# Rescheduling the block-inverse tail of the RWKV-7 chunk recurrence across VectorE, ScalarE and TensorE

A Trainium2 kernel in raw Bass, reviewed for correctness before it was run.

## The reference

~~~python
import math
import jax, jax.numpy as jnp
from jax import lax
import numpy as np
D_MODEL = 1024
BATCH = 1
SEQ = 512
DEPTH = 2
CHUNK = 64
N_META = 16
D_FF = 2816
N_BRANCH = 3
BRANCH_W = 512
RW_HEADS = 8
RW_HEAD = 64
RW_LORA_W = 64
RW_LORA_A = 64
RW_LORA_G = 128
RW_COLS = 3 * BRANCH_W + RW_LORA_W + RW_LORA_A + RW_LORA_G
RW_GN_EPS = 64e-5
ML_HEADS = 4
ML_HEAD = 128
ML_CONV = 4
ML_CHUNK = 64
ML_COLS = 4 * BRANCH_W + 2 * ML_HEADS
DSA_HEADS = 8
DSA_HEAD = 64
DSA_LATENT = 128
IDX_HEADS = 8
IDX_HEAD = 64
TOPK_MAX = 256
QBLOCK = 128
DSA_COLS = BRANCH_W + DSA_LATENT + IDX_HEADS * IDX_HEAD + IDX_HEAD + IDX_HEADS
GATE_COLS = N_BRANCH * D_MODEL
N_IN = RW_COLS + ML_COLS + DSA_COLS + GATE_COLS
NORM_EPS = 1e-6
kernel_name = "hybrid_rwkv7_mlstm_dsa_macaron_encoder"
def _split(x, sizes):
    return jnp.split(x, np.cumsum(sizes)[:-1].tolist(), axis=-1)
def _chunk_ids(t_len):
    pos = jnp.arange(t_len)
    return jnp.where(pos < N_META, 0, 1 + (pos - N_META) // CHUNK)
def _rms_norm(x, g):
    xf = x.astype(jnp.float32)
    y = xf * lax.rsqrt(jnp.mean(xf * xf, axis=-1, keepdims=True) + NORM_EPS)
    return (y * g.astype(jnp.float32)).astype(x.dtype)
def _swiglu(x, w_in, w_out):
    gate, up = jnp.split(x @ w_in, 2, axis=-1)
    return (jax.nn.silu(gate) * up) @ w_out
def _causal_dwconv(x, w, b):
    k_w, c = w.shape
    y = lax.conv_general_dilated(x, w[:, None, :].astype(x.dtype), window_strides=(1,),
                                 padding=[(k_w - 1, 0)], dimension_numbers=("NWC", "WIO", "NWC"),
                                 feature_group_count=c)
    return y + b
def _rwkv7_scan(r, w, k, v, kh, a):
    b, _, h, n = r.shape
    def step(s, xs):
        r_t, w_t, k_t, v_t, kh_t, a_t = xs
        sk = jnp.einsum("bhvk,bhk->bhv", s, kh_t)
        s = (s * w_t[:, :, None, :] - sk[..., None] * (a_t * kh_t)[:, :, None, :]
             + v_t[..., None] * k_t[:, :, None, :])
        return s, jnp.einsum("bhvk,bhk->bhv", s, r_t)
    xs = tuple(jnp.moveaxis(t, 1, 0) for t in (r, w, k, v, kh, a))
    _, y = lax.scan(step, jnp.zeros((b, h, n, n), jnp.float32), xs)
    return jnp.moveaxis(y, 0, 1)
def _rwkv7_mixer(p, mu, w0, w_up, a0, a_up, g_up, k_k, k_a, r_k, gn_gain, gn_bias):
    bsz, t_len, _ = p.shape
    f32 = jnp.float32
    prev = jnp.pad(p, ((0, 0), (1, 0), (0, 0)))[:, :-1]
    p = p + (prev - p) * mu
    r, k, v, w_lo, a_lo, g_lo = _split(p, (BRANCH_W, BRANCH_W, BRANCH_W, RW_LORA_W, RW_LORA_A, RW_LORA_G))
    d = (w0 + jnp.tanh(w_lo) @ w_up).astype(f32)
    decay = jnp.exp(-math.exp(-0.5) * jax.nn.sigmoid(d))
    a = jax.nn.sigmoid(a0 + a_lo @ a_up)
    gate = jax.nn.sigmoid(g_lo) @ g_up
    def heads(t):
        return t.astype(f32).reshape(bsz, t_len, RW_HEADS, RW_HEAD)
    kappa = heads(k * k_k)
    kh = kappa / jnp.maximum(jnp.sqrt(jnp.sum(kappa * kappa, axis=-1, keepdims=True)), 1e-12)
    k = k * (1.0 + (a - 1.0) * k_a)
    r_h, k_h, v_h, a_h = heads(r), heads(k), heads(v), heads(a)
    w_h = decay.reshape(bsz, t_len, RW_HEADS, RW_HEAD)
    y = _rwkv7_scan(r_h, w_h, k_h, v_h, kh, a_h)
    mean = jnp.mean(y, axis=-1, keepdims=True)
    var = jnp.mean((y - mean) ** 2, axis=-1, keepdims=True)
    y = (y - mean) * lax.rsqrt(var + RW_GN_EPS)
    y = y * gn_gain.astype(f32).reshape(RW_HEADS, RW_HEAD) + gn_bias.astype(f32).reshape(RW_HEADS, RW_HEAD)
    y = y + jnp.sum(r_h * k_h * r_k.astype(f32), axis=-1, keepdims=True) * v_h
    return (y.reshape(bsz, t_len, BRANCH_W) * gate.astype(f32)).astype(p.dtype)
def _mlstm_mixer(p, conv_w, conv_b, i_bias, f_bias, norm_gain):
    bsz, t_len, _ = p.shape
    f32 = jnp.float32
    qk, v, o, ig, fg = _split(p, (2 * BRANCH_W, BRANCH_W, BRANCH_W, ML_HEADS, ML_HEADS))
    qk = jax.nn.silu(_causal_dwconv(qk, conv_w, conv_b))
    q, k = jnp.split(qk, 2, axis=-1)
    nc = -(-t_len // ML_CHUNK)
    pad = nc * ML_CHUNK - t_len
    def to_chunks(t):
        t = jnp.pad(t.astype(f32), [(0, 0), (0, pad)] + [(0, 0)] * (t.ndim - 2))
        t = t.reshape((bsz, nc, ML_CHUNK) + t.shape[2:])
        return jnp.transpose(t, (1, 0, 3, 2) + tuple(range(4, t.ndim)))
    hd = (bsz, t_len, ML_HEADS, ML_HEAD)
    q_c = to_chunks(q.reshape(hd))
    k_c = to_chunks(k.reshape(hd)) * ML_HEAD ** -0.5
    v_c = to_chunks(v.reshape(hd))
    ig_c = to_chunks(ig + i_bias)
    lf_c = jax.nn.log_sigmoid(to_chunks(fg + f_bias))
    tril = jnp.tril(jnp.ones((ML_CHUNK, ML_CHUNK), bool))
    def step(carry, xs):
        c_st, n_st, m_st = carry
        q_t, k_t, v_t, i_t, lf_t = xs
        b = jnp.cumsum(lf_t, axis=-1)
        g_tot = b[..., -1]
        log_d = jnp.where(tril, b[..., :, None] - b[..., None, :] + i_t[..., None, :], -jnp.inf)
        m_j = jnp.maximum(b + m_st[..., None], jnp.max(log_d, axis=-1))
        s = jnp.einsum("bhjd,bhsd->bhjs", q_t, k_t) * jnp.exp(log_d - m_j[..., None])
        inter = jnp.exp(b + m_st[..., None] - m_j)
        num = jnp.einsum("bhjs,bhsd->bhjd", s, v_t) + inter[..., None] * jnp.einsum("bhvk,bhjk->bhjv", c_st, q_t)
        den = jnp.sum(s, axis=-1) + inter * jnp.einsum("bhk,bhjk->bhj", n_st, q_t)
        h = num / jnp.maximum(jnp.abs(den), jnp.exp(-m_j))[..., None]
        w_log = g_tot[..., None] - b + i_t
        m_new = jnp.maximum(g_tot + m_st, jnp.max(w_log, axis=-1))
        wgt = jnp.exp(w_log - m_new[..., None])
        dec = jnp.exp(g_tot + m_st - m_new)
        c_st = dec[..., None, None] * c_st + jnp.einsum("bhsv,bhsk->bhvk", wgt[..., None] * v_t, k_t)
        n_st = dec[..., None] * n_st + jnp.einsum("bhs,bhsk->bhk", wgt, k_t)
        return (c_st, n_st, m_new), h
    init = (jnp.zeros((bsz, ML_HEADS, ML_HEAD, ML_HEAD), f32),
            jnp.zeros((bsz, ML_HEADS, ML_HEAD), f32),
            jnp.zeros((bsz, ML_HEADS), f32))
    _, h = lax.scan(step, init, (q_c, k_c, v_c, ig_c, lf_c))
    h = jnp.transpose(h, (1, 0, 3, 2, 4)).reshape(bsz, nc * ML_CHUNK, ML_HEADS, ML_HEAD)[:, :t_len]
    h = h * lax.rsqrt(jnp.mean(h * h, axis=-1, keepdims=True) + NORM_EPS)
    h = h.reshape(bsz, t_len, BRANCH_W) * norm_gain.astype(f32)
    return (jax.nn.sigmoid(o.astype(f32)) * h).astype(p.dtype)
def _dsa_mixer(p, kv_norm, w_uk, w_uv, top_k):
    bsz, t_len, _ = p.shape
    f32 = jnp.float32
    q, c_kv, q_idx, k_idx, w_idx = _split(p, (BRANCH_W, DSA_LATENT, IDX_HEADS * IDX_HEAD, IDX_HEAD, IDX_HEADS))
    c_kv = _rms_norm(c_kv, kv_norm)
    q = q.reshape(bsz, t_len, DSA_HEADS, DSA_HEAD)
    q_lat = jnp.einsum("bthd,hdc->bthc", q, w_uk) * DSA_HEAD ** -0.5
    q_idx = q_idx.reshape(bsz, t_len, IDX_HEADS, IDX_HEAD)
    w_idx = w_idx * (IDX_HEADS * IDX_HEAD) ** -0.5
    cid = _chunk_ids(t_len)
    nb = -(-t_len // QBLOCK)
    pad = nb * QBLOCK - t_len
    def blocks(t):
        t = jnp.pad(t, [(0, 0), (0, pad)] + [(0, 0)] * (t.ndim - 2))
        return jnp.moveaxis(t.reshape((bsz, nb, QBLOCK) + t.shape[2:]), 1, 0)
    q_cid = jnp.pad(cid, (0, pad), mode="edge").reshape(nb, QBLOCK)
    def attend(args):
        ql, qi, wi, qc = args
        s = jnp.einsum("bqhd,bkd->bqhk", qi, k_idx)
        score = jnp.einsum("bqhk,bqh->bqk", jax.nn.relu(s), wi).astype(f32)
        allowed = cid[None, :] <= qc[:, None]
        score = jnp.where(allowed[None], score, -jnp.inf)
        top_s, top_i = lax.top_k(score, top_k)
        valid = jnp.isfinite(top_s)
        kv = jax.vmap(lambda c, i: c[i])(c_kv, top_i)
        logits = jnp.einsum("bqhc,bqkc->bqhk", ql, kv).astype(f32)
        logits = jnp.where(valid[:, :, None, :], logits, -jnp.inf)
        prob = jax.nn.softmax(logits, axis=-1).astype(kv.dtype)
        return jnp.einsum("bqhk,bqkc->bqhc", prob, kv)
    o = lax.map(attend, (blocks(q_lat), blocks(q_idx), blocks(w_idx), q_cid))
    o = jnp.moveaxis(o, 0, 1).reshape(bsz, nb * QBLOCK, DSA_HEADS, DSA_LATENT)[:, :t_len]
    y = jnp.einsum("bthc,hcd->bthd", o, w_uv)
    return y.reshape(bsz, t_len, BRANCH_W)
def setup_inputs(seed: int = 0) -> dict:
    key = jax.random.key(seed)
    ks = iter(jax.random.split(key, 32))
    f32 = jnp.float32
    def nrm(shape, scale):
        return jax.random.normal(next(ks), shape, f32) * scale
    return {
        "x": nrm((BATCH, SEQ, D_MODEL), 1.0),
        "meta_tokens": nrm((N_META, D_MODEL), 1.0),
        "norm_gain": 1.0 + nrm((DEPTH, 6, D_MODEL), 0.02),
        "ffn_w_in": nrm((DEPTH, 2, D_MODEL, 2 * D_FF), D_MODEL ** -0.5),
        "ffn_w_out": nrm((DEPTH, 2, D_FF, D_MODEL), D_FF ** -0.5),
        "w_in": nrm((DEPTH, D_MODEL, N_IN), D_MODEL ** -0.5),
        "rw_mu": jax.random.uniform(next(ks), (DEPTH, RW_COLS), f32),
        "rw_w0": jnp.linspace(-6.5, -1.5, BRANCH_W, dtype=f32) + nrm((DEPTH, BRANCH_W), 0.1),
        "rw_w_up": nrm((DEPTH, RW_LORA_W, BRANCH_W), RW_LORA_W ** -0.5),
        "rw_a0": nrm((DEPTH, BRANCH_W), 0.1),
        "rw_a_up": nrm((DEPTH, RW_LORA_A, BRANCH_W), RW_LORA_A ** -0.5),
        "rw_g_up": nrm((DEPTH, RW_LORA_G, BRANCH_W), RW_LORA_G ** -0.5),
        "rw_k_k": 0.85 + nrm((DEPTH, BRANCH_W), 0.02),
        "rw_k_a": 1.0 + nrm((DEPTH, BRANCH_W), 0.02),
        "rw_r_k": nrm((DEPTH, RW_HEADS, RW_HEAD), 0.1),
        "rw_gn_gain": 1.0 + nrm((DEPTH, BRANCH_W), 0.02),
        "rw_gn_bias": nrm((DEPTH, BRANCH_W), 0.02),
        "ml_conv_w": nrm((DEPTH, ML_CONV, 2 * BRANCH_W), ML_CONV ** -0.5),
        "ml_conv_b": nrm((DEPTH, 2 * BRANCH_W), 0.02),
        "ml_i_bias": nrm((DEPTH, ML_HEADS), 0.1),
        "ml_f_bias": jnp.linspace(3.0, 6.0, ML_HEADS, dtype=f32) + nrm((DEPTH, ML_HEADS), 0.1),
        "ml_norm_gain": 1.0 + nrm((DEPTH, BRANCH_W), 0.02),
        "dsa_kv_norm": 1.0 + nrm((DEPTH, DSA_LATENT), 0.02),
        "dsa_w_uk": nrm((DEPTH, DSA_HEADS, DSA_HEAD, DSA_LATENT), DSA_HEAD ** -0.5),
        "dsa_w_uv": nrm((DEPTH, DSA_HEADS, DSA_LATENT, DSA_HEAD), DSA_LATENT ** -0.5),
        "w_branch": nrm((DEPTH, N_BRANCH, BRANCH_W, D_MODEL), BRANCH_W ** -0.5),
        "w_out": nrm((DEPTH, D_MODEL, D_MODEL), D_MODEL ** -0.5),
    }
def reference(x, meta_tokens, norm_gain, ffn_w_in, ffn_w_out, w_in, rw_mu, rw_w0, rw_w_up, rw_a0,
              rw_a_up, rw_g_up, rw_k_k, rw_k_a, rw_r_k, rw_gn_gain, rw_gn_bias, ml_conv_w, ml_conv_b,
              ml_i_bias, ml_f_bias, ml_norm_gain, dsa_kv_norm, dsa_w_uk, dsa_w_uv, w_branch, w_out):
    bsz, seq, d = x.shape
    top_k = min(TOPK_MAX, seq // 4)
    h = jnp.concatenate([jnp.broadcast_to(meta_tokens.astype(x.dtype)[None], (bsz, N_META, d)), x], axis=1)
    t_len = seq + N_META
    for l in range(DEPTH):
        g = norm_gain[l]
        h = h + 0.5 * _rms_norm(_swiglu(_rms_norm(h, g[0]), ffn_w_in[l, 0], ffn_w_out[l, 0]), g[1])
        u = _rms_norm(h, g[2])
        p_rw, p_ml, p_dsa, p_gate = _split(u @ w_in[l], (RW_COLS, ML_COLS, DSA_COLS, GATE_COLS))
        y_rw = _rwkv7_mixer(p_rw, rw_mu[l], rw_w0[l], rw_w_up[l], rw_a0[l], rw_a_up[l], rw_g_up[l],
                            rw_k_k[l], rw_k_a[l], rw_r_k[l], rw_gn_gain[l], rw_gn_bias[l])
        y_ml = _mlstm_mixer(p_ml, ml_conv_w[l], ml_conv_b[l], ml_i_bias[l], ml_f_bias[l], ml_norm_gain[l])
        y_dsa = _dsa_mixer(p_dsa, dsa_kv_norm[l], dsa_w_uk[l], dsa_w_uv[l], top_k)
        branches = jnp.stack([y_rw, y_ml, y_dsa], axis=2)
        proj = jnp.einsum("btgc,gcd->btgd", branches, w_branch[l])
        gates = jax.nn.sigmoid(p_gate.reshape(bsz, t_len, N_BRANCH, d))
        mixed = jnp.sum(gates * proj, axis=2) @ w_out[l]
        h = h + _rms_norm(mixed, g[3])
        h = h + 0.5 * _rms_norm(_swiglu(_rms_norm(h, g[4]), ffn_w_in[l, 1], ffn_w_out[l, 1]), g[5])
    return h[:, N_META:]
_drawn_inputs = setup_inputs
def setup_inputs(seed=0):
    import zlib
    import numpy as np
    out = dict(_drawn_inputs(seed))
    spreads = {}
    factors = {'rw_k_k': 3.073,
     'rw_gn_gain': 2.938,
     'ml_conv_b': 2.812,
     'ml_i_bias': 64.0,
     'ml_norm_gain': 2.836,
     'dsa_kv_norm': 3.766}
    for name, (base, spread) in spreads.items():
        noise = np.random.default_rng([zlib.crc32(name.encode()), seed]).standard_normal(out[name].shape)
        drawn = base * np.exp(spread * noise) if base else spread * noise
        out[name] = __import__('jax').numpy.asarray(drawn.astype(out[name].dtype))
    for name, factor in factors.items():
        out[name] = (out[name] * factor).astype(out[name].dtype)
    return out
~~~

## The kernel before

This version passed the check below.

Parts that the change does not touch are left out, as marked.

~~~python
import math
from contextlib import ExitStack
import numpy as np
import concourse.bass as bass
from concourse import mybir
F32 = mybir.dt.float32
F32R = mybir.dt.float32r
ALU = mybir.AluOpType
ACT = mybir.ActivationFunctionType
AX = mybir.AxisListType.X
ds = bass.ds
P = 128
D_MODEL, SEQ, N_META, DEPTH, D_FF = 1024, 512, 16, 2, 2816
T = SEQ + N_META
H2 = T // 2
KD = D_MODEL // P
KF = D_FF // P
BW = 512
RW_COLS, ML_COLS = 1792, 2056
C_IG = RW_COLS + 2048
C_DSA = RW_COLS + ML_COLS
C_KIDX = C_DSA + BW + P + 512
C_GATE = C_KIDX + 64 + 8
N_IN = C_GATE + 3 * D_MODEL
EPS = 1e-6
GN_EPS = 64e-5
CH = 16
GC = 3
NC = T // CH
NG = T // (CH * GC)
TOPK = 128
FILL, TAKEN, NEG = -3.0e38, -3.3e38, -1.0e30
DECAY = -math.exp(-0.5)
G_NORM, G_CONVW, G_CONVB, G_MU, G_W0, G_A0, G_KK, G_KA, G_RK, G_GG, G_GB, G_MLN, G_KVN = (
    0, 48, 80, 88, 102, 106, 110, 114, 118, 122, 126, 130, 134)
G_END = 135
T_R, T_K, T_V, T_WA, T_G = 0, 4, 8, 12, 13
T_MQ, T_MK, T_MV, T_MO = 14, 18, 22, 26
T_DQ, T_CKV, T_QI = 30, 34, 35
NPROJ = 39
QT = [(0, N_META)] + [(N_META + P * j, P) for j in range(SEQ // P)]
ST_ = [(s, min(P, T - s)) for s in range(0, T, P)]
# ... lines 43 to 56 left out
def build_program(nc, x, meta_tokens, norm_gain, ffn_w_in, ffn_w_out, w_in, rw_mu, rw_w0, rw_w_up,
# ... lines 58 to 61 left out
    with ctx:
        sems, names, named, signals = [], {}, {}, []
        def sem(name):
            s = ctx.enter_context(nc.semaphore(name))
# ... lines 66 to 73 left out
        def sb(stack, name, shape, dt=F32, side="left"):
            names[name] = names.get(name, 0) + 1
            return stack.enter_context(nc.sbuf_tensor(f"{name}_{names[name]}", shape, dt, side=side))
        PS = ctx.enter_context(nc.psum_tensor("PS", [P, 8, 512], F32))
# ... lines 78 to 229 left out
        class Lead:
# ... lines 231 to 283 left out
            def tensor_post(self, pe):
                self.column_sums(ssq[:, 2], True, False)
                self.column_sums(ssq[:, 1], False, True).then_inc(S("summed"), 1)
                self.occupy(pe, 4)
                self.spread_out(pe, 0)
# ... lines 289 to 349 left out
        def phase_post_norm(st):
            lead = Lead(st, None, None, (4, 6, 0), False)
            with nc.Block() as block:
                @block.scalar
# ... lines 354 to 385 left out
        def phase_ffn(hh, hl, l, which, pre, gain):
            with ExitStack() as st:
                R = 4
                W, WH, WL = (sb(st, n, [P, R, 4, P], dt) for n, dt in (("W", F32), ("W_high", F32R), ("W_low", F32R)))
# ... lines 390 to 393 left out
                NI = KF // 2
                NIN = 2 * 2 * KF
                PARTS = tuple((k0, min(4, KF - k0)) for k0 in range(0, KF, 4))
                NOUT = len(PARTS) * KD
# ... lines 398 to 401 left out
                with nc.Block() as block:
                    @block.sync
                    def _(sp):
                        def load(n, r, src):
                            sp.wait_ge(S("split"), n + 1)
                            sp.sem_inc(S("asked"), 1)
                            sp.dma_start(W[:, r, 0:src.shape[1]], src).then_inc(landed[r], 16)
                        sp.sem_inc(S("split"), R)
                        for n, (t, k0) in enumerate(first):
                            load(n, n % R, wi[:, k0:k0 + 4, t // 2 * P + t % 2 * D_FF:t // 2 * P + t % 2 * D_FF + P])
# ... lines 412 to 422 left out
                    def _(g):
                        def low(n, r, nk):
                            g.wait_ge(S("high"), n + 1)
                            g.sem_inc(S("pool_passed"), 1)
                            g.tensor_tensor(WL[:, r, 0:nk], W[:, r, 0:nk], WH[:, r, 0:nk].bitcast(F32), ALU.subtract
                                            ).then_inc(S("split"), 1)
# ... lines 429 to 434 left out
                    def _(pe):
# ... lines 436 to 442 left out
                        def tile(i, s):
                            pe.wait_ge(dve_evac, 4 * i + s + 1)
                            for q in range(2):
                                pe.wait_ge(S("split"), 8 * i + 2 * s + q + 1 + R)
                                for j in range(4):
                                    product(s, (2 * s + q) % R, j, 4 * q + j)
                        pe.sem_inc(S("unit_done"), R)
                        lead.tensor_post(pe)
                        for k in range(KD):
# ... lines 452 to 457 left out
                            lead.tensor_square(pe, k)
                        pe.sem_inc(dve_evac, 4)
                        pe.wait_ge(S("sums_read"), 1)
                        tile(0, 2)
# ... lines 462 to 488 left out
                    def _(act):
                        def high(n, turn, r, nk):
                            act.wait_ge(landed[r], 16 * turn + 16)
                            act.wait_ge(S("unit_done"), n + 1)
                            act.sem_inc(S("act_passed"), 1)
                            nc.scalar.activation(WH[:, r, 0:nk], W[:, r, 0:nk], ACT.Copy).then_inc(S("high"), 1)
                        def silu(i, j):
# ... lines 496 to 520 left out
                    def _(v):
# ... lines 522 to 524 left out
                        with v.Fori(0, NI) as i:
                            for j in range(2):
# ... lines 527 to 530 left out
                                v.wait_ge(S("gate_out"), 2 * i + j + 1)
                                v.sem_inc(dve_evac, 1)
                                v.wait_ge(S("unit_done"), 8 * i + 4 * j + 4 + R)
                                nc.vector.tensor_tensor(halves(hid[:, j]), ps(1), halves(rs[:]), ALU.mult
# ... lines 535 to 552 left out
        def phase_merge(gates, y_of, mh, ml, l, gain, st):
            R = 4
            W, WH, WL = (sb(st, n, [P, R, 4, P], dt) for n, dt in (("W", F32), ("W_high", F32R), ("W_low", F32R)))
# ... lines 556 to 567 left out
            NU = len(units)
# ... lines 569 to 571 left out
            NG = 2 * KD
            done = S("unit_done")
            out = Out(st, gain, 1.0, done)
            with nc.Block() as block:
# ... lines 576 to 658 left out
                def _(v):
                    own = Chain(v, dve_own)
                    tt = nc.vector.tensor_tensor
                    def y_low(s):
                        for k in range(4):
                            v.wait_ge(S("y_high"), 4 * s + k + 1)
                            tt(yl[:, k], y_of[s][:, k], yh[:, k].bitcast(F32), ALU.subtract).then_inc(S("y_low"), 1)
                    y_low(0)
                    out.gains(v)
                    for m in range(KD):
                        v.wait_ge(done, at_unit["b", 0, m, 0] + 1)
                        v.wait_ge(S("first_gate"), m + 1)
                        tt(halves(gates[:, m]), branch_ps(m), halves(gates[:, m]), ALU.mult).then_inc(S("multiplied"), 1)
                    for s in (1, 2):
                        y_low(s)
                        for m in range(KD):
# ... lines 675 to 677 left out
                            v.wait_ge(act_evac, n + 1)
                            tt(halves(part[:, q % 2]), branch_ps(q), halves(gt[:, n % 4]), ALU.mult
                               ).then_inc(S("multiplied"), 1)
                            v.wait_ge(S("multiplied"), q + 1)
                            own(tt(x, x, part[:, q % 2], ALU.add))
                            if s == 2:
                                own(nc.vector.tensor_copy(mh[:, m], x))
                                tt(ml[:, m], x, mh[:, m].bitcast(F32), ALU.subtract).then_inc(S("mixture"), 1)
                    out.add(v)
        def phase_end(st):
# ... lines 688 to 713 left out
        def phase_rwkv(pj, pj_dsa, tok, y_of, l, st):
# ... lines 715 to 742 left out
            RAW = 4
            lead = Lead(early, [s4[:, i] for i in range(4)], G_NORM + 2 * KD, (0, 2, 1), False)
            ORDER = (T_WA,) + tuple(range(T_K, T_K + 4)) + (T_G,) + tuple(range(T_R, T_R + 4)) + tuple(
                range(T_V, T_V + 4))
# ... lines 747 to 762 left out
            with nc.Block() as block:
# ... lines 764 to 782 left out
                def _(v):
# ... lines 784 to 789 left out
                    def mix(i):
                        t = ORDER[i]
                        v.wait_ge(S("d_out"), i + 1)
                        own(nc.vector.scalar_tensor_tensor(
                            out=pj[:, t, 1:T], in0=raw[:, i % RAW, 0:T - 1], scalar=col(G_MU, t), in1=pj[:, t, 1:T],
                            op0=ALU.mult, op1=ALU.add))
                        v.sem_inc(S("mixed"), 1)
                    mix(0)
                    for m in range(4):
# ... lines 799 to 815 left out
                    for m in range(4):
                        mix(10 + m)
                        v.wait_ge(S("kappa_spread"), m + 1)
                        own(nc.vector.tensor_tensor(halves(kh[:, m]), halves(kh[:, m]), spread2(m), ALU.mult))
                        v.sem_inc(S("kappa_scaled"), 1)
                    v.wait_ge(S("sigmoid"), 8)
                    for m in range(4):
# ... lines 823 to 829 left out
                    own(nc.vector.tensor_tensor(p_c, by_chunk(kh), by_chunk(s1[:]), ALU.mult))
                    v.sem_inc(S("kh_used"), 1)
                    own(nc.vector.tensor_tensor(r_, r_, s2[:], ALU.mult))
                    ends = by_chunk(s2[:])[:, :, :, CH - 1:CH].broadcast_to([P, NC, 4, CH])
# ... lines 834 to 841 left out
                def _(act):
# ... lines 843 to 850 left out
                    act.wait_ge(S("omm"), 1)
                    lead.scalar(act, lambda act, k: dense.after(act, 0 if k is None else 4, False)
                                if k in (None, 5) else None)
                    dense.after(act, 8, False)
                    dense.after(act, 12, False)
                    dense.after(act, 16)
                    act.wait_ge(S("mixed"), 1)
# ... lines 858 to 951 left out
            sg = sb(rec, "sg", [P, 2, GC, 5, 64])
            tk = sb(rec, "tk", [P, 2, GC, 3, 64])
            rr = sb(rec, "rr", [P, GC, P])
            bm, vm, um, mm, nn = (sb(rec, n, [P, GC, 4, 64]) for n in ("bm", "vm", "um", "mm", "nn"))
            n2, n4 = (sb(rec, n, [P, GC, 2, 64]) for n in ("n2", "n4"))
            n8, za, zb, qp = (sb(rec, n, [P, GC, 64]) for n in ("n8", "za", "zb", "qp"))
            xx = sb(rec, "xx", [P, GC, 2, 64])
            state = sb(rec, "state", [P, 4, 64])
            V, BT, CT = range(3)
            X_P, X_V = range(2)
            PAR = (slice(0, 64), slice(64, P))
            gw = GC * CH
            tps = PS[:, 3:5].rearrange("p a b -> p (a b)")[:, 0:768].rearrange("p (c k n) -> p c k n", c=GC, k=4)
            nps = PS[:, 5, 0:GC * P].rearrange("p (c k n) -> p c k n", c=GC, k=2)
            solved = PS[:, 5, 0:GC * P].rearrange("p (c k n) -> p c k n", c=GC, k=2)
            wps = PS[:, 0, 0:GC * 64].rearrange("p (c n) -> p c n", c=GC)
            zps = PS[:, 1, 256:256 + GC * 64].rearrange("p (c n) -> p c n", c=GC)
            sps = PS[:, 6, 0:256].rearrange("p (a n) -> p a n", a=4)
            yps = PS[:, 7, 0:GC * 64].rearrange("p (c n) -> p c n", c=GC)
            n_ps = (PS[:, 3, 0:256], PS[:, 3, 256:512], PS[:, 4, 0:256])
            flat = lambda t: t.rearrange("p a n -> p (a n)")
            def tokens(t, g, c):
                t0 = g * gw + c * CH
                return t[:, :, t0:t0 + CH]
            with nc.Block() as block:
                @block.vector
                def _(v):
                    own = Chain(v, dve_own)
                    tt = nc.vector.tensor_tensor
                    def add_inputs(p, c):
                        v.wait_ge(S("stepped"), GC * p + c + 1)
                        if c == 0:
                            v.wait_ge(S("inputs_out"), p + 1)
                        tt(state[:], sps, nn[:, c], ALU.add).then_inc(S("state"), 1)
                    nc.vector.memset(state[:], 0.0).then_inc(S("state"), 1)
                    for g in range(NG):
                        s = g % 2
                        if g:
                            add_inputs(g - 1, 0)
                        v.wait_ge(S("products"), g + 1)
                        tt(sg[:, s].rearrange("p c k n -> p c (k n)"), PS[:, 0:GC, 0:320],
                           flat(causal[:]).unsqueeze(1).broadcast_to([P, GC, 320]), ALU.mult
                           ).then_inc(S("masked"), 1)
                        v.wait_ge(S("masked"), g + 1)
                        own(tt(za[:], sg[:, s, :, 0], eye2[:].unsqueeze(1).broadcast_to([P, GC, 64]), ALU.add))
                        if g:
                            add_inputs(g - 1, 1)
                        v.wait_ge(S("squared"), 3 * g + 1)
                        own(nc.vector.tensor_copy(n2[:], nps))
                        v.sem_inc(S("powers"), 1)
                        v.wait_ge(S("squared"), 3 * g + 2)
                        nc.vector.tensor_copy(n4[:], nps)
                        own(tt(zb[:], zps, za[:], ALU.add))
                        v.sem_inc(S("powers"), 1)
                        if g:
                            add_inputs(g - 1, 2)
                        for c in range(GC):
                            w = s2[:, :, g * gw + (c + 1) * CH - 1:g * gw + (c + 1) * CH]
                            tt(mm[:, c], eye2[:].unsqueeze(1).broadcast_to([P, 4, 64]),
                               w.broadcast_to([P, 4, 64]), ALU.mult)
                        v.wait_ge(S("squared"), 3 * g + 3)
                        nc.vector.tensor_copy(n8[:], nps[:, :, 0])
                        own(tt(za[:], zps, zb[:], ALU.add))
                        v.sem_inc(S("powers"), 1)
                        v.wait_ge(S("last_factor"), g + 1)
                        tt(zb[:], zps, za[:], ALU.add).then_inc(S("inverse"), 1)
                        v.wait_ge(S("solution"), g + 1)
                        tt(um[:], xx[:, :, X_V].unsqueeze(2).broadcast_to([P, GC, 4, 64]),
                           pairmask[:].unsqueeze(1).broadcast_to([P, GC, 4, 64]), ALU.mult
                           ).then_inc(S("solution_masked"), 1)
                        v.wait_ge(S("transfer"), g + 1)
                        for c in range(GC):
                            tt(qp[:, c].rearrange("p (a t) -> p a t", a=4), zps[:, c].rearrange("p (a t) -> p a t", a=4),
                               tokens(r_, g, c), ALU.add)
                        own(tt(mm[:].rearrange("p c a n -> p c (a n)"), mm[:].rearrange("p c a n -> p c (a n)"),
                               PS[:, 0:GC, 0:256], ALU.add))
                        v.sem_inc(S("transfer_out"), 1)
                    for c in range(GC):
                        add_inputs(NG - 1, c)
                @block.scalar
                def _(act):
                    copy = lambda dst, src: nc.scalar.activation(dst, src, ACT.Copy)
                    def y_out(p):
                        act.wait_ge(S("stepped"), GC * p + GC)
                        for c in range(GC):
                            last = copy(tokens(yb, p, c), yps[:, c].rearrange("p (a t) -> p a t", a=4))
                        last.then_inc(S("y_out"), 1)
                    for g in range(NG):
                        s = g % 2
                        act.wait_ge(S("turned"), g + 1)
                        copy(tk[:, s], tps[:, :, 1:4]).then_inc(S("rows"), 1)
                        copy(rr[:, :, 0:64], tps[:, :, 0])
                        act.wait_ge(S("read_in"), g + 1)
                        copy(rr[:, :, 64:P], wps).then_inc(S("sides"), 1)
                        if g:
                            y_out(g - 1)
                        act.wait_ge(S("solved"), g + 1)
                        copy(xx[:], solved).then_inc(S("solution"), 1)
                        act.wait_ge(S("inputs"), g + 1)
                        copy(nn[:].rearrange("p c a n -> p (c a n)"),
                             PS[:, 3:5].rearrange("p a b -> p (a b)")[:, 0:768]).then_inc(S("inputs_out"), 1)
                    y_out(NG - 1)
                @block.gpsimd
                def _(p):
                    msk = pairmask[:].unsqueeze(1).broadcast_to([P, GC, 4, 64])
                    for g in range(NG):
                        p.wait_ge(S("rows"), g + 1)
                        if g:
                            p.wait_ge(S("inputs"), g)
                        p.tensor_tensor(bm[:], tk[:, g % 2, :, BT].unsqueeze(2).broadcast_to([P, GC, 4, 64]), msk,
                                        ALU.mult)
                        p.tensor_tensor(vm[:], tk[:, g % 2, :, V].unsqueeze(2).broadcast_to([P, GC, 4, 64]), msk,
                                        ALU.mult).then_inc(S("rows_masked"), 1)
                @block.tensor
                def _(pe):
                    def both(dst, lhs, rhs, start=True, stop=True):
                        for sl in PAR:
                            last = nc.tensor.matmul(dst(sl), lhs(sl), rhs(sl), start=start, stop=stop,
                                                    skip_group_check=True)
                        return last
                    def step(p, s, c):
                        if c == 0:
                            if p:
                                pe.wait_ge(S("y_out"), p)
                            pe.wait_ge(S("transfer_out"), p + 1)
                        both(lambda sl: yps[sl, c], lambda sl: tk[sl, s, c, V], lambda sl: sg[sl, s, c, 3], stop=False)
                        both(lambda sl: yps[sl, c], lambda sl: xx[sl, c, X_V], lambda sl: sg[sl, s, c, 1], start=False,
                             stop=False)
                        pe.wait_ge(S("state"), GC * p + c + 1)
                        for a in range(4):
                            both(lambda sl: sps[sl, a], lambda sl: mm[sl, c, a], lambda sl: state[sl, a])
                        for a in range(4):
                            last = both(lambda sl: yps[sl, c, a * CH:(a + 1) * CH], lambda sl: state[sl, a],
                                        lambda sl: qp[sl, c, a * CH:(a + 1) * CH], start=False, stop=a == 3)
                        last.then_inc(S("stepped"), 1)
                    for g in range(NG):
# ... lines 1088 to 1090 left out
                        for c in range(GC):
                            whole = lambda t, sl: t[sl, GC * g + c].rearrange("p a t -> p (a t)")
                            for k, lhs, rhs in ((0, b_c, p_c), (2, c_c, p_c), (4, p_c, b_c)):
                                both(lambda sl: PS[sl, c, 64 * k:64 * k + 64], lambda sl: whole(lhs, sl),
                                     lambda sl: whole(rhs, sl))
                            for k, lhs in ((1, b_c), (3, c_c)):
                                last = both(lambda sl: PS[sl, c, 64 * k:64 * k + 64], lambda sl: whole(lhs, sl),
                                            lambda sl: tokens(r_[sl], g, c))
                        last.then_inc(S("products"), 1)
                        if g:
                            pe.wait_ge(S("inputs_out"), g)
                        for c in range(GC):
                            whole = lambda t, sl: t[sl, GC * g + c].rearrange("p a t -> p (a t)")
                            for k, src in enumerate((p_c, v_c, bt_c, ct_c)):
                                last = both(lambda sl: tps[sl, c, k], lambda sl: whole(src, sl), lambda sl: eye2[sl])
                        last.then_inc(S("turned"), 1)
                        if g:
                            step(g - 1, 1 - s, 1)
                        pe.wait_ge(S("masked"), g + 1)
                        for c in range(GC):
                            both(lambda sl: nps[sl, c, 0], lambda sl: sg[sl, s, c, 0], lambda sl: sg[sl, s, c, 4])
                            last = both(lambda sl: nps[sl, c, 1], lambda sl: sg[sl, s, c, 4], lambda sl: sg[sl, s, c, 0])
                        last.then_inc(S("squared"), 1)
                        pe.wait_ge(S("rows"), g + 1)
                        for c in range(GC):
                            last = both(lambda sl: wps[sl, c], lambda sl: sg[sl, s, c, 2], lambda sl: tk[sl, s, c, V])
                        last.then_inc(S("read_in"), 1)
                        pe.wait_ge(S("powers"), 3 * g + 1)
                        for c in range(GC):
                            both(lambda sl: nps[sl, c, 0], lambda sl: n2[sl, c, 1], lambda sl: n2[sl, c, 0])
                            both(lambda sl: nps[sl, c, 1], lambda sl: n2[sl, c, 0], lambda sl: n2[sl, c, 1])
                            last = both(lambda sl: zps[sl, c], lambda sl: n2[sl, c, 0], lambda sl: za[sl, c])
                        last.then_inc(S("squared"), 1)
                        if g:
                            step(g - 1, 1 - s, 2)
                        pe.wait_ge(S("powers"), 3 * g + 2)
                        for c in range(GC):
                            both(lambda sl: nps[sl, c, 0], lambda sl: n4[sl, c, 1], lambda sl: n4[sl, c, 0])
                            last = both(lambda sl: zps[sl, c], lambda sl: n4[sl, c, 0], lambda sl: zb[sl, c])
                        last.then_inc(S("squared"), 1)
                        pe.wait_ge(S("powers"), 3 * g + 3)
                        for c in range(GC):
                            last = both(lambda sl: zps[sl, c], lambda sl: n8[sl, c], lambda sl: za[sl, c])
                        last.then_inc(S("last_factor"), 1)
                        pe.wait_ge(S("sides"), g + 1)
                        pe.wait_ge(S("inverse"), g + 1)
                        for c in range(GC):
                            last = both(lambda sl: PS[sl, 5, c * P:(c + 1) * P], lambda sl: zb[sl, c],
                                        lambda sl: rr[sl, c])
                        last.then_inc(S("solved"), 1)
                        pe.wait_ge(S("rows_masked"), g + 1)
                        for c in range(GC):
                            both(lambda sl: n_ps[c][sl], lambda sl: tk[sl, s, c, CT], lambda sl: flat(vm[sl, c]),
                                 start=c != 1, stop=False)
                        pe.wait_ge(S("solution"), g + 1)
                        for c in range(GC):
                            both(lambda sl: zps[sl, c], lambda sl: xx[sl, c, X_P], lambda sl: sg[sl, s, c, 1])
                            last = both(lambda sl: PS[sl, c, 0:256], lambda sl: xx[sl, c, X_P],
                                        lambda sl: flat(bm[sl, c]))
                        last.then_inc(S("transfer"), 1)
                        pe.wait_ge(S("solution_masked"), g + 1)
                        for c in range(GC):
                            last = both(lambda sl: n_ps[c][sl], lambda sl: tk[sl, s, c, BT],
                                        lambda sl: flat(um[sl, c]), start=False)
                        last.then_inc(S("inputs"), 1)
                    for c in range(GC):
                        step(NG - 1, (NG - 1) % 2, c)
            clear()
            rec.close()
            with nc.Block() as block:
                y = yb
                pair = lambda q: PS[:, 2 * q:2 * q + 2, 0:H2]
                B_PAIR, S_PAIR, G_PAIR = (1, 2, 1, 2), (3, 1, 3, 1), (0, 2, 0, 2)
                @block.vector
                def _(v):
                    own = Chain(v, dve_own)
                    stt = nc.vector.scalar_tensor_tensor
                    def bonus_terms(m):
                        stt(out=s2[:, m].rearrange("p (c t) -> p c t", t=CH), in0=r_[:, m].rearrange(
                            "p (c t) -> p c t", t=CH), scalar=col(G_RK, m), in1=c_c[:, :, m],
                            op0=ALU.mult, op1=ALU.mult).then_inc(S("bonus_terms"), 1)
                    def bonus_out(m):
                        v.wait_ge(S("bonus"), m + 1)
                        nc.vector.tensor_tensor(halves(s1[:, m]), pair(B_PAIR[m]), halves(v_[:, m]), ALU.mult
                                                ).then_inc(S("bonus_out"), 1)
                    def scaled(m):
                        v.wait_ge(S("var_spread"), m + 1)
                        nc.vector.tensor_tensor(y[:, m], y[:, m], spread(S_PAIR[m]), ALU.mult
                                                ).then_inc(S("scaled"), 1)
                    def joined(m):
                        v.wait_ge(S("scaled"), m + 1)
                        v.wait_ge(S("bonus_out"), m + 1)
                        stt(out=y[:, m], in0=y[:, m], scalar=col(G_GG, m), in1=s1[:, m], op0=ALU.mult, op1=ALU.add
# ... lines 1184 to 1267 left out
        class Dense:
            UK, RING = 4, 3
            def __init__(self, st, wv, columns, put, banks, pair=False):
                self.W = sb(st, "dW", [P, self.RING, self.UK, P])
                self.WH = sb(st, "dW_high", [P, self.RING, self.UK, P], F32R)
# ... lines 1273 to 1351 left out
        def phase_dsa(pj, tok, pj_ml, y_of, l, st):
            H = 8
# ... lines 1354 to 1366 left out
            sq = lg[:, 2]
            flat = lambda b: PS[:, b:b + 2].rearrange("p a n -> p (a n)")
            ckv = pj[:, CKV]
            NQ = len(QT)
# ... lines 1371 to 1373 left out
            START = (8, 4, 4)
            TWO, THREE = ((2, 2), (2, 2)), ((1, 2), (1, 2), (1, 1))
            PER_STEP = (TWO + THREE + TWO + TWO + THREE + TWO + TWO) * 2 + ((0, 0),) * H
# ... lines 1377 to 1386 left out
            with nc.Block() as block:
# ... lines 1388 to 1397 left out
                def _(pe):
                    def index(j, hd):
# ... lines 1400 to 1405 left out
                        for k0, k1 in spans(t0 + n):
                            last = nc.tensor.matmul(flat(2 * q)[0:n, k0:k1], pj[b:b + 64, QI + hd // 2, t0:t0 + n],
                                                    pj[b:b + 64, KI, k0:k1], start=True, stop=True)
                        last.then_inc(S("index"), 1)
                    def logits(j, hd):
# ... lines 1411 to 1416 left out
                        for k0, k1 in spans(t0 + n):
                            last = nc.tensor.matmul(flat(2 * q)[0:n, k0:k1], qlat[:, hd, t0:t0 + n],
                                                    pj[:, CKV, k0:k1], start=True, stop=True)
                        last.then_inc(S("logits"), 1)
# ... lines 1421 to 1493 left out
                def _(act):
                    def relus(j, hd):
# ... lines 1496 to 1498 left out
                        if s >= 2:
                            act.wait_ge(S("scored"), s - 1)
                        nc.scalar.activation(relu[0:n1, q, 0:nk1], flat(2 * q)[0:n1, 0:nk1], ACT.Relu
                                             ).then_inc(S("relu"), 1)
                    def exponentials(j, hd):
# ... lines 1504 to 1572 left out
                def _(v):
                    own = Chain(v, dve_own)
                    assert TOPK == 16 * H
                    def scores(j):
                        n, nk = QT[j][1], sum(QT[j])
                        for hd in range(H):
# ... lines 1579 to 1583 left out
                            else:
                                own(nc.vector.scalar_tensor_tensor(
                                    out=score[0:n, 0:nk], in0=relu[0:n, q, 0:nk], scalar=wi[0:n, j, hd:hd + 1],
                                    in1=score[0:n, 0:nk], op0=ALU.mult, op1=ALU.add))
                            v.sem_inc(S("scored"), 1)
                        own(nc.vector.memset(score[0:64, nk - 64:nk], FILL))
                    def select(j):
# ... lines 1591 to 1607 left out
                    for j, (t0, n) in enumerate(QT):
# ... lines 1609 to 1612 left out
                        def maxima(hd):
# ... lines 1614 to 1618 left out
                            own(nc.vector.tensor_tensor_reduce(
                                out=lg[0:n, q, 0:nk], in0=flat(2 * (hd % 2))[0:n, 0:nk], in1=bias[0:n, j % 2, 0:nk],
                                scale=1.0, scalar=TAKEN, op0=ALU.add, op1=ALU.max, accum_out=stat[0:n, q, 0:1]))
                            v.sem_inc(S("logits_out"), 1)
                            own(nc.vector.tensor_scalar(stat[0:n, q, 1:2], stat[0:n, q, 0:1], -1.0, None, ALU.mult))
                            v.sem_inc(S("max"), 1)
                        maxima(0)
                        maxima(1)
# ... lines 1627 to 1644 left out
        def phase_mlstm(pj, tok, gates, y_of, l, st):
            H = 4
            MQ, MK, MV, MO = 0, 4, 8, 12
            NS = len(ST_)
# ... lines 1649 to 1659 left out
            rq = sb(st, "ml_rq", [P, 4 * len(ST_)])
            flat = lambda b: PS[:, b:b + 2].rearrange("p a n -> p (a n)")
            hy = y_of[1]
            put = lambda act, t, ps: nc.scalar.activation(halves(gates[:, t]), ps, ACT.Copy)
            dense = Dense(st, w_in[ds(l, 1)].rearrange("a (k p) n -> p (a k) n", p=P),
                          [((0, C_GATE + P * t, P),) for t in range(KD)], put, (6, 2, 6, 2, 6, 6, 6, 6))
            BEFORE = 5 * KD
            PER_STEP = (2, 1, 1, 2, 1, 1) * 3 + (0, 0)
# ... lines 1668 to 1672 left out
            SPREAD = (0, 4, 2, 0)
            def spans(j0):
                return ((j0, 512), (512, T)) if j0 < 512 else ((512, T),)
            with nc.Block() as block:
# ... lines 1677 to 1683 left out
                def _(pe):
# ... lines 1685 to 1723 left out
                    def scores(e):
# ... lines 1725 to 1728 left out
                        for j0, j1 in spans(s0):
                            last = nc.tensor.matmul(flat(2 * (e % 2))[0:n, j0:j1], cv[:, MK + hd, s0:s0 + n],
                                                    cv[:, MQ + hd, j0:j1], start=True, stop=True)
                        last.then_inc(S("scores"), 1)
                    scores(0)
                    pe.wait_ge(S("floor_out"), 1)
                    for e, (hd, i) in enumerate(steps):
# ... lines 1736 to 1742 left out
                        for j0, j1 in spans(s0):
                            nc.tensor.matmul(
                                flat(4)[:, j0:j1], vt[0:n, i, hd * P:(hd + 1) * P], ss[0:n, e % 2, j0:j1],
                                start=i == 0, stop=i == (NS - 1 if j0 == 512 else NS - 2), skip_group_check=True)
                        for j in range(i, NS):
                            t0, m = ST_[j]
                            last = nc.tensor.matmul(sums[0:m, 4 * j + hd:4 * j + hd + 1], ss[0:n, e % 2, t0:t0 + m],
                                                    ones[0:n, 0:1], start=False, stop=j == i, skip_group_check=True)
                        last.then_inc(S("summed"), 1)
                    pe.wait_ge(S("h_squares"), 1)
# ... lines 1753 to 1775 left out
                def _(v):
# ... lines 1777 to 1783 left out
                    own(last)
                    v.sem_inc(S("gates_in"), 1)
                    own(nc.vector.tensor_scalar(cv[:, 0], pj[:, 0], prm[:, G_CONVW + 24:G_CONVW + 25],
                                                prm[:, G_CONVB:G_CONVB + 1], ALU.mult, ALU.add))
                    for m in range(8):
# ... lines 1789 to 1791 left out
                        for back in (1, 2, 3):
                            c = G_CONVW + 8 * (3 - back) + m
                            own(nc.vector.scalar_tensor_tensor(
                                out=cv[:, m, back:T], in0=pj[:, m, 0:T - back], scalar=prm[:, c:c + 1],
                                in1=cv[:, m, back:T], op0=ALU.mult, op1=ALU.add))
                        v.sem_inc(S("convolved"), 1)
                    v.wait_ge(S("softplus"), 1)
                    own(nc.vector.tensor_scalar(gf[:], gf[:], 0.0, None, ALU.min))
                    own(nc.vector.tensor_tensor(gf[:], gf[:], msum[:], ALU.subtract))
                    own(nc.vector.tensor_tensor_scan(bsum[:], one4, gf[:], 0.0, ALU.mult, ALU.add))
                    own(nc.vector.tensor_tensor(tmp4[:], gi[:], bsum[:], ALU.subtract))
                    v.sem_inc(S("a"), 1)
                    own(nc.vector.tensor_tensor_scan(msum[:], tmp4[:], tmp4[:], 0.0, ALU.max, ALU.max))
                    own(nc.vector.tensor_tensor(bsum[:], bsum[:], msum[:], ALU.add))
                    own(nc.vector.tensor_scalar(bsum[:], bsum[:], -1.0, 85.0, ALU.mult, ALU.min))
                    own(nc.vector.tensor_scalar(msum[:], msum[:], -1.0, None, ALU.mult))
                    v.sem_inc(S("m"), 1)
                    v.wait_ge(S("a_turned"), 1)
                    for j, (t0, n) in enumerate(ST_):
# ... lines 1811 to 1856 left out
                    v.wait_ge(S("h_rsqrt"), 1)
                    tt(rq[:], rq[:], den[:], ALU.mult).then_inc(S("factor"), 1)
                    for m in range(4):
                        v.wait_ge(S("h_spread"), m + 1)
# ... lines 1861 to 1865 left out
                def _(act):
# ... lines 1867 to 1889 left out
                    def sums_out(hd):
                        act.wait_ge(S("summed"), NS * (hd + 1))
                        nc.scalar.activation(hy[:, hd], flat(4)[:, 0:T], ACT.Copy).then_inc(S("sums_out"), 1)
                    for e, (hd, i) in enumerate(steps):
                        s0, n = ST_[i]
# ... lines 1895 to 1949 left out
_INS = ["x", "meta_tokens", "norm_gain", "ffn_w_in", "ffn_w_out", "w_in", "rw_mu", "rw_w0", "rw_w_up", "rw_a0",
        "rw_a_up", "rw_g_up", "rw_k_k", "rw_k_a", "rw_r_k", "rw_gn_gain", "rw_gn_bias", "ml_conv_w", "ml_conv_b",
        "ml_i_bias", "ml_f_bias", "ml_norm_gain", "dsa_kv_norm", "dsa_w_uk", "dsa_w_uv", "w_branch", "w_out"]
def kernel(**inputs):
# ... lines 1954 to 1957 left out
    for name in _INS:
        a = np.ascontiguousarray(inputs[name])
        arrays[f"in_{name}"] = a
        args.append(nc.dram_tensor(f"in_{name}", a.shape, mybir.dt.from_np(a.dtype), kind="ExternalInput").ap())
    args.append(nc.dram_tensor("out_0", (1, SEQ, D_MODEL), F32, kind="ExternalOutput").ap())
# ... lines 1963 to 1966 left out
~~~

## The change

The change shortens the serial tail of the block-inverse computation in each group of three chunks. The copy of the eighth power `n8` out of PSUM moves to ScalarE under a new semaphore `eighth`, so that VectorE only does the two sums on the critical path. The diagonal decay matrices `mm` are built later, while VectorE would otherwise wait for the solution. On TensorE the three independent products into `n_ps` are spread through the waits for `powers`, `inverse` and `solution`.

~~~diff
--- before.py
+++ after.py
@@ -1004,18 +1004,16 @@
                         own(tt(zb[:], zps, za[:], ALU.add))
                         v.sem_inc(S("powers"), 1)
                         if g:
                             add_inputs(g - 1, 2)
+                        v.wait_ge(S("squared"), 3 * g + 3)
+                        tt(za[:], zps, zb[:], ALU.add).then_inc(S("powers"), 1)
+                        v.wait_ge(S("last_factor"), g + 1)
+                        tt(zb[:], zps, za[:], ALU.add).then_inc(S("inverse"), 1)
                         for c in range(GC):
                             w = s2[:, :, g * gw + (c + 1) * CH - 1:g * gw + (c + 1) * CH]
                             tt(mm[:, c], eye2[:].unsqueeze(1).broadcast_to([P, 4, 64]),
                                w.broadcast_to([P, 4, 64]), ALU.mult)
-                        v.wait_ge(S("squared"), 3 * g + 3)
-                        nc.vector.tensor_copy(n8[:], nps[:, :, 0])
-                        own(tt(za[:], zps, zb[:], ALU.add))
-                        v.sem_inc(S("powers"), 1)
-                        v.wait_ge(S("last_factor"), g + 1)
-                        tt(zb[:], zps, za[:], ALU.add).then_inc(S("inverse"), 1)
                         v.wait_ge(S("solution"), g + 1)
                         tt(um[:], xx[:, :, X_V].unsqueeze(2).broadcast_to([P, GC, 4, 64]),
                            pairmask[:].unsqueeze(1).broadcast_to([P, GC, 4, 64]), ALU.mult
                            ).then_inc(S("solution_masked"), 1)
@@ -1044,8 +1042,10 @@
                         act.wait_ge(S("read_in"), g + 1)
                         copy(rr[:, :, 64:P], wps).then_inc(S("sides"), 1)
                         if g:
                             y_out(g - 1)
+                        act.wait_ge(S("squared"), 3 * g + 3)
+                        copy(n8[:], nps[:, :, 0]).then_inc(S("eighth"), 1)
                         act.wait_ge(S("solved"), g + 1)
                         copy(xx[:], solved).then_inc(S("solution"), 1)
                         act.wait_ge(S("inputs"), g + 1)
                         copy(nn[:].rearrange("p c a n -> p (c a n)"),
@@ -1127,22 +1127,26 @@
                         for c in range(GC):
                             both(lambda sl: nps[sl, c, 0], lambda sl: n4[sl, c, 1], lambda sl: n4[sl, c, 0])
                             last = both(lambda sl: zps[sl, c], lambda sl: n4[sl, c, 0], lambda sl: zb[sl, c])
                         last.then_inc(S("squared"), 1)
+                        def own_inputs(c):
+                            both(lambda sl: n_ps[c][sl], lambda sl: tk[sl, s, c, CT], lambda sl: flat(vm[sl, c]),
+                                 start=c != 1, stop=False)
+                        pe.wait_ge(S("sides"), g + 1)
+                        pe.wait_ge(S("rows_masked"), g + 1)
+                        own_inputs(0)
                         pe.wait_ge(S("powers"), 3 * g + 3)
+                        pe.wait_ge(S("eighth"), g + 1)
                         for c in range(GC):
                             last = both(lambda sl: zps[sl, c], lambda sl: n8[sl, c], lambda sl: za[sl, c])
                         last.then_inc(S("last_factor"), 1)
-                        pe.wait_ge(S("sides"), g + 1)
+                        own_inputs(1)
                         pe.wait_ge(S("inverse"), g + 1)
                         for c in range(GC):
                             last = both(lambda sl: PS[sl, 5, c * P:(c + 1) * P], lambda sl: zb[sl, c],
                                         lambda sl: rr[sl, c])
                         last.then_inc(S("solved"), 1)
-                        pe.wait_ge(S("rows_masked"), g + 1)
-                        for c in range(GC):
-                            both(lambda sl: n_ps[c][sl], lambda sl: tk[sl, s, c, CT], lambda sl: flat(vm[sl, c]),
-                                 start=c != 1, stop=False)
+                        own_inputs(2)
                         pe.wait_ge(S("solution"), g + 1)
                         for c in range(GC):
                             both(lambda sl: zps[sl, c], lambda sl: xx[sl, c, X_P], lambda sl: sg[sl, s, c, 1])
                             last = both(lambda sl: PS[sl, c, 0:256], lambda sl: xx[sl, c, X_P],
~~~

## The check

The check is the build for the chip, then a run in the instruction-level simulator with its race detector on. The run must end, and the outputs must be finite and agree with the reference within bounds. The ways it can end:

A. it passes
B. a data race: two accesses to the same memory (SBUF, PSUM or DRAM) that nothing orders, a PSUM bank conflict among them
C. a semaphore race: a wait that different increments can meet, or an increment or clear that is not ordered with a wait and can change what the wait sees
D. deadlock or hang: instructions wait on each other for ever, whether the build finds the cycle, the simulator stops, or the run times out
E. NaN or inf turns up in an output or on the way
F. wrong values: finite, but they differ from the reference by more than the check allows
G. a read of memory that was never written or still holds another tile's data, or an access out of bounds
H. the build refuses the kernel: no space, an operand or instruction that the hardware rules do not allow, or a check of the builder such as low-precision accumulation
I. the chip stops the program with an error

## The review, before the run

**`n8`, now written by ScalarE.** ScalarE waits `squared` at 3g+3, copies bank 5 and increments `eighth`. TensorE waits `eighth` at g+1 before the matmuls that read `n8`. The `solved` products that overwrite bank 5 come later still. The previous group's reads of `n8` precede `squared` 3g+3 in TensorE's order. Safe.

**`powers`.** There are three increments per group, all from VectorE. The third now rides on `tt(za[:], zps, zb[:], ALU.add)`, so it fires on completion. The next increment lies behind the `last_factor` wait, so no wait can be met by the wrong one. `za` is read by the following `tt(zb...)` only after `powers` → TensorE → `last_factor`, so dropping `own` from that instruction is safe for `za` and `zb`.

**Deadlock.** Before `eighth`, ScalarE needs `turned` g+1, `read_in` g+1, `stepped` 3g (through `y_out`) and `squared` 3g+3. TensorE issues all the matmuls behind these before it waits for `eighth`. `rows_masked` needs `rows` g+1 and `inputs` g, both earlier. No cycle.

**`own_inputs` and banks 3 and 4.** `sides` follows both ScalarE reads of `tps`, so overwriting is allowed. `own_inputs(0)` starts bank 3 and clears its written-bits. `own_inputs(1)` with `start=False` then overwrites its clear columns, and the matmuls issued between them write bank 1 only. Bank 4 starts on its own. While these run, VectorE reads banks 1 and 6 and ScalarE reads banks 5 and 7, so there is no bank conflict.

**`mm` against TensorE.** `add_inputs(g - 1, 2)` waits for `stepped` 3g, so the old `mm` has been consumed before it is rewritten. Safe.

**`mm` against VectorE itself: the place of least trust.** Three instructions `tt(mm[:, c], eye2..., w...)` write `mm` without an increment. Later `own(tt(mm..., mm..., PS[:, 0:GC, 0:256], ALU.add))` reads and rewrites it.

Before the change, the three writes were followed by `own(tt(za[:], zps, zb[:], ALU.add))`. That made VectorE wait for its own completion, and in-order completion covered the `mm` writes too. Now the writes sit after `tt(zb...).then_inc(S("inverse"), 1)`, and that `own` has gone.

The waits left between write and read, at g = 0, are these:
- `v.wait_ge(S("solution"), 1)`: ScalarE ← `solved` ← `inverse`. `inverse` was raised by the instruction before the `mm` writes, so it proves nothing about them.
- `tt(um...).then_inc(S("solution_masked"), 1)`: its completion would cover `mm`, but VectorE never waits for it. TensorE does, only after it has raised `transfer`.
- `v.wait_ge(S("transfer"), 1)`: TensorE raised it after `solution`, so it also reaches back only to `inverse`.
- Three `qp` instructions, with no increment and no wait.

The wait inside the final `own` comes after its own read. No semaphore path therefore leads from the three writes to that read, nor to the write in place.

The Trainium skill's VectorE page says the pipeline drain is not a data-visibility fence and that a same-engine read-after-write needs a semaphore. It also reports that one intervening instruction removed the staleness measured on the chip. Four intervene here, so the values may well be right. A detector that goes by semaphore order would still report the pair. The kernel follows that discipline elsewhere: `v.wait_ge(S("masked"), g + 1)` follows VectorE's own `masked` increment, and `v.wait_ge(S("scaled"), m + 1)` does the same.

**Other points.** The arithmetic is unchanged, and the `n8` shapes match at [P, GC, 64]. One extra semaphore name could matter only if the hidden pool is full.

A 0.13, B 0.80, C 0.02, D 0.01, E 0.005, F 0.01, G 0.005, H 0.015, I 0.005.

Forecast: B

## The result

The version failed with a data race.

~~~text
RaceCondition: Single-core race (core 0)
READ(mm_1) without proper synchronization with prior op WRITE(mm_1) which is DVE instruction #265, but this READ is only synchronized with DVE instructions through #264.
Prior Instruction I-5540 : DVE TensorTensor out=[dt.float32@mm_1_set:[[768, 128], [1, 256]]] in=[dt.float32@eye2_1_set:[[64, 128], [0, 4], [1, 64]], dt.float32@rw_s1_1_set+15:[[2112, 128], [528, 4], [0, 64]]] op=AluOpType.mult 
Current Instruction I-5549 : DVE TensorTensor out=[dt.float32@mm_1_set:[[768, 128], [1, 768]]] in=[dt.float32@mm_1_set:[[768, 128], [1, 768]], dt.float32@PS_set:[[4096, 128], [512, 3], [1, 256]]] op=AluOpType.add  update:S[dve_own]++1
~~~

## The repair

A later version passed the same check. Against the failing version:

~~~diff
--- before.py
+++ after.py
@@ -1006,27 +1006,28 @@
                         if g:
                             add_inputs(g - 1, 2)
                         v.wait_ge(S("squared"), 3 * g + 3)
                         tt(za[:], zps, zb[:], ALU.add).then_inc(S("powers"), 1)
                         v.wait_ge(S("last_factor"), g + 1)
                         tt(zb[:], zps, za[:], ALU.add).then_inc(S("inverse"), 1)
                         for c in range(GC):
                             w = s2[:, :, g * gw + (c + 1) * CH - 1:g * gw + (c + 1) * CH]
                             tt(mm[:, c], eye2[:].unsqueeze(1).broadcast_to([P, 4, 64]),
-                               w.broadcast_to([P, 4, 64]), ALU.mult)
+                               w.broadcast_to([P, 4, 64]), ALU.mult).then_inc(S("decayed"), 1)
                         v.wait_ge(S("solution"), g + 1)
                         tt(um[:], xx[:, :, X_V].unsqueeze(2).broadcast_to([P, GC, 4, 64]),
                            pairmask[:].unsqueeze(1).broadcast_to([P, GC, 4, 64]), ALU.mult
                            ).then_inc(S("solution_masked"), 1)
                         v.wait_ge(S("transfer"), g + 1)
                         for c in range(GC):
                             tt(qp[:, c].rearrange("p (a t) -> p a t", a=4), zps[:, c].rearrange("p (a t) -> p a t", a=4),
                                tokens(r_, g, c), ALU.add)
+                        v.wait_ge(S("decayed"), GC * (g + 1))
                         own(tt(mm[:].rearrange("p c a n -> p c (a n)"), mm[:].rearrange("p c a n -> p c (a n)"),
                                PS[:, 0:GC, 0:256], ALU.add))
                         v.sem_inc(S("transfer_out"), 1)
                     for c in range(GC):
                         add_inputs(NG - 1, c)
                 @block.scalar
                 def _(act):
                     copy = lambda dst, src: nc.scalar.activation(dst, src, ACT.Copy)
                     def y_out(p):
~~~

## Which parts matter

Each of these was run through the same check:

- only the part of the repair at lines 1015 to 1015 (from `w.broadcast_to([P, 4, 64]), ALU.mult)`) of the failing version: failed with a data race, as before
- only the part of the repair at lines 1024 to 1024 (from `own(tt(mm[:].rearrange("p c a n -> p c (a n)"), mm[:].rearrange("p c a`) of the failing version: deadlocked ("DeadlockException: Deadlock detected! / simulate(): machine quiescent with 53 timeline(s) still parked — deadlock: /   core 0 I-5550: parked on SemWait { wait: SyncWait { sync_type: semaphore, id: 135, ant_name: Some("signal10"), wait_mode: sem_ge_imm, wait_value: Some(3), wait_reg: None }, receive_overhead_ns: 7 }")

## Why

The fault is the new place of the three writes of `mm`. They now follow `tt(zb[:], zps, za[:], ALU.add).then_inc(S("inverse"), 1)` and carry no increment. The next user of `mm` on VectorE is `own(tt(mm[:]..., mm[:]..., PS[:, 0:GC, 0:256], ALU.add))`, which reads and rewrites it.

The message fixes the trip. The prior write reads its decay operand at offset +15 and writes `mm_1` from its start. With `g * gw + (c + 1) * CH - 1` and CH = 16, that is g = 0, c = 0.

From I-5540 to I-5549 the numbers fit VectorE's code order if each wait takes one number:
- two more `mm` writes;
- the `solution` wait;
- `um`;
- the `transfer` wait;
- three `qp` sums;
- the read.

So the write called #265 directly follows the `zb` sum, which makes that sum #264.

"Only synchronized ... through #264" is then exact. `inverse` is raised by #264. TensorE waits for it and raises `solved`. ScalarE waits for that and raises `solution`, for which VectorE waits. `transfer` comes from TensorE after `solution` and covers no later VectorE instruction. `um` raises `solution_masked`, but VectorE does not wait for it, and TensorE waits for it only after raising `transfer`. The `qp` sums carry no increment. Nothing that VectorE waits for before the read reports #265 or the two writes after it.

In the old order the writes stood before the `za` and `zb` sums. A completion of `zb` also covered the earlier VectorE instructions, so the path from `inverse` to `solution` already ordered the `mm` writes before the read. The move lost that cover. The loss of `own` on the `za` sum was not needed for the fault: with `own` kept there, the moved writes would still lie after it (not run).

The repair has two parts, and the runs of parts show that both are needed.
- The increments alone, `.then_inc(S("decayed"), 1)`, failed with a data race as before: a completion that nobody waits for orders nothing.
- The wait alone deadlocked. In code order the waiter is `v.wait_ge(S("decayed"), GC * (g + 1))` after the `qp` sums. Its increments should come earlier on the same engine, from the `mm` writes, but that variant has none. At g = 0 the value is 3, which matches the printed wait value. The printed line names no engine and calls the semaphore "signal10", so its identity is inferred.

Together they cure the fault. Each group adds three increments, so 3(g + 1) is reached only when all writes of groups 0 to g have completed. The wait precedes both the read and the rewrite. It is a real ordering, not a way to silence the check.

The rest of the change stays as it was in the version that passed: `n8` on ScalarE with `eighth`, the split `own_inputs`, and the `za` sum that raises `powers` directly. None of it caused the failure.

The tool stopped at the first pair. That the writes for c = 1 and c = 2 would be reported too follows from the code only. A lighter repair, with the loop moved back above the `zb` sum, is not run.

## On a chip

No chip run is shown. The Trainium skill's page "VectorE: DVE Perf Modes" says that the drain does not make a same-engine read-after-write safe, but that one intervening DVE operation removed the staleness it measured; here `um` and three `qp` sums stand between the last write and the read. Wrong values are therefore unlikely on that evidence, though nothing in the code guarantees the order.

## The review in hindsight

The deciding step was to follow each wait between the `mm` writes and the read back to the VectorE instruction it proves complete. "`inverse` was raised by the instruction before the `mm` writes, so it proves nothing about them" is what the tool says with "#264".

There is one gap. The review credits the old safety to `own(tt(za[:], zps, zb[:], ALU.add))` and counts its removal as part of the fault. The printed lines show a second cover: in the old order `inverse` was raised after the `mm` writes, so the `solution` wait reached past them without `own`. The move alone decides.

It also states that "The wait inside the final `own` comes after its own read". The body of `Chain` is not printed, but the evidence supports this: Python issues `tt(...)` before `own` runs, and the printed I-5549 shows an update and no wait. The conclusion did not need it: if `own` waited first, for earlier chained instructions, the last of those is the `zb` sum after `squared` at 3g + 2, which lies before the moved writes.

## What to carry to other kernels

When an instruction is moved past an increment, list every later wait that used to cover it through that increment, including paths that go out through other engines and come back. For each write read again on the same engine within one Block and with no explicit drain between, name the semaphore whose increment fires on the completion of that write, or of a later instruction that the engine completes after it, and whose wait stands before the read, on that engine or on a path that goes out through other engines and comes back. Such a pair needs both halves: the increment alone left the race, and the wait alone deadlocked.
